# A change to a kernel

A Trainium2 kernel in raw Bass. Each change is traced through the code before it is run; then its result is given, and at the end why.

## The inputs

From the reference program:

~~~python
D_MODEL = 1024
BATCH = 1
SEQ = 512
DEPTH = 2
S5_WIDTH = D_MODEL // 2
S5_GROUP_CH = 16
S5_GROUPS = S5_WIDTH // S5_GROUP_CH
S5_STATE = 64
LRU_WIDTH = D_MODEL // 2
LRU_BLOCKS = 8
LRU_BLOCK_DIM = LRU_WIDTH // LRU_BLOCKS
CONV_WIDTH = 4
RG_C = 8.0
EVEN_IN = S5_WIDTH + 2 * LRU_WIDTH
EVEN_OUT = S5_WIDTH + LRU_WIDTH
MLA_HEADS = 8
Q_LORA = 384
KV_LORA = 256
NOPE_DIM = 128
ROPE_DIM = 64
V_DIM = 128
QK_DIM = NOPE_DIM + ROPE_DIM
MLA_IN = Q_LORA + KV_LORA + ROPE_DIM
ROPE_THETA = 10000.0
Q_BLOCK = 128
N_GROUPS = 8
EXPERTS_PER_GROUP = 8
N_EXPERTS = N_GROUPS * EXPERTS_PER_GROUP
TOP_K = 2
D_EXPERT = 256
MOE_BLOCK = 128
N_EVEN = (DEPTH + 1) // 2
N_ODD = DEPTH // 2
RMS_EPS = 1e-6
NEG_INF = -1e30
kernel_name = "hybrid_s5_rglru_mla_hmoe"
~~~

The reference program's inputs, by name, type and shape:

~~~text
x: float32 [1, 512, 1024]
positions: int32 [1, 512]
ev_norm: float32 [1, 1024]
ev_w_in: float32 [1, 1024, 1536]
s5_lambda_re: float32 [1, 32, 64]
s5_lambda_im: float32 [1, 32, 64]
s5_log_dt: float32 [1, 32]
s5_b_re: float32 [1, 32, 64, 16]
s5_b_im: float32 [1, 32, 64, 16]
s5_c_re: float32 [1, 32, 16, 64]
s5_c_im: float32 [1, 32, 16, 64]
s5_d: float32 [1, 32, 16]
s5_glu_w: float32 [1, 512, 512]
s5_glu_b: float32 [1, 512]
lru_conv_w: float32 [1, 4, 512]
lru_conv_b: float32 [1, 512]
lru_wa: float32 [1, 8, 64, 64]
lru_ba: float32 [1, 512]
lru_wi: float32 [1, 8, 64, 64]
lru_bi: float32 [1, 512]
lru_lambda: float32 [1, 512]
ev_w_out: float32 [1, 1024, 1024]
od_norm: float32 [1, 1024]
mla_w_in: float32 [1, 1024, 704]
mla_cq_norm: float32 [1, 384]
mla_ckv_norm: float32 [1, 256]
mla_w_uq: float32 [1, 384, 1536]
mla_w_ukv: float32 [1, 256, 2048]
mla_q_norm: float32 [1, 192]
mla_k_norm: float32 [1, 192]
mla_w_o: float32 [1, 1024, 1024]
ffn_norm: float32 [2, 1024]
moe_w_group: float32 [2, 1024, 8]
moe_b_group: float32 [2, 8]
moe_w_expert: float32 [2, 1024, 64]
moe_b_expert: float32 [2, 64]
moe_w1: float32 [2, 64, 1024, 256]
moe_w3: float32 [2, 64, 1024, 256]
moe_w2: float32 [2, 64, 256, 1024]
~~~

## The kernel

This version passes the check below. Parts that the changes do not touch are left out, as marked.

~~~python
import math
import concourse.bass as bass
from concourse import mybir
from contextlib import ExitStack
import numpy as np
F32 = mybir.dt.float32
I32 = mybir.dt.int32
ALU = mybir.AluOpType
ACT = mybir.ActivationFunctionType
AX = mybir.AxisListType
P = 128
D = 1024
T = 512
TC = T // P
KC = D // P
W5 = 512
MT = W5 // P
NS5 = 16
LC = 4
NC = T // LC
H = 8
QL, KVL, NOPE, ROPE, VD = 384, 256, 128, 64, 128
QK = NOPE + ROPE
MLA_IN = QL + KVL + ROPE
ATT_SCALE = 1.0 / math.sqrt(QK)
NG, EG = 8, 8
NE = NG * EG
DE = 256
FC = DE // P
CAP = 32
ROWS = 4 * CAP
HEAVY = 8
STATIC = 6
OVMAX = 2 * T // CAP - 1
NOROW = 8 * T
FAR = 1048576.0
EPS = 1e-6
ROUND = 12582912.0
TWO_PI = 2.0 * math.pi
# ... lines 40 to 42 left out
RING = 4
def strips(block):
    if block < 2:
        return [(64 * g, 64, 2 * block + g) for g in range(2)]
    if block < 6:
        return [(64 * g, 64, 2 * block + 2 + g) for g in range(2)]
    if block == 6:
        return [(32 * g, 32, r) for g, r in enumerate((4, 5, 14, 15))]
    return [(32 * g, 32, 4 * block - 12 + g) for g in range(4)]
ORDER = [0, 1, 6] + [b for i in range(4) for b in (2 + i, 7 + 3 * i, 8 + 3 * i, 9 + 3 * i)]
NP = len(ORDER)
NBLK = NP
TIMES = [(p, r) for p, b in enumerate(ORDER) for _, _, r in strips(b)]
WHEN = {r: t for t, (p, r) in enumerate(TIMES)}
PASS_AT = [p for p, r in TIMES]
C_ID, C_UP, C_ONE, C_ID2, C_MASK = 0, 128, 256, 384, 448
C_T, C_I, C_DESC, C_INVF = 576, 1088, 1120, 1128
C_LATE, C_ROW, C_WIDE, C_ID8, C_PIX = 1160, 1224, 1288, 1352, 1360
C_END = 1361
# ... lines 62 to 81 left out
        np.float32(10000.0), np.arange(0, ROPE, 2, dtype=np.float32) / np.float32(ROPE), dtype=np.float32)
    return c
def hybrid_decoder(nc, a, out):
    ctx = ExitStack()
    with ctx:
        def sb(name, shape, dt=F32):
            return ctx.enter_context(nc.sbuf_tensor(name, shape, dt))
        def sem(name):
            return ctx.enter_context(nc.semaphore(name))
# ... lines 91 to 103 left out
        ps = ctx.enter_context(nc.psum_tensor("ps", [P, 8, 512], F32))
# ... lines 105 to 111 left out
        def small(n):
            s = smalls[:, spot[0]:spot[0] + n]
            spot[0] += n
            assert spot[0] <= 922
            return s
# ... lines 117 to 121 left out
        hrow = [nc.dram_tensor(f"hrow{l}", [T, D], F32, kind="Internal").ap() for l in range(2)]
# ... lines 123 to 139 left out
        def vlink(ins):
            chain["v"] += 1
            ins.then_inc(s_v, 1)
            nc.vector.wait_ge(s_v, chain["v"])
        def glink(ins):
            chain["g"] += 1
            ins.then_inc(s_g, 1)
            nc.gpsimd.wait_ge(s_g, chain["g"])
        def alink(ins):
            chain["a"] += 1
            ins.then_inc(s_a, 1)
            nc.scalar.wait_ge(s_a, chain["a"])
        V, S, G, TE = nc.vector, nc.scalar, nc.gpsimd, nc.tensor
        junk = [r3[:, 0:1024]] + 3 * [scr[:, 0:1024]]
        s_xr = sem("s_xr")
        s_x = [sem(f"s_x{c}") for c in range(TC)]
        xready = [lambda c: (s_x[c], 16), lambda c: (s_xr, 2 * c + 2),
                  lambda c: (s_ca, 8 * (NP - 1) + 2 * c + 2), lambda c: (s_xr, 8 + 2 * c + 2)]
        def nbank(n, c):
            return 2 * ((0, 1, 2, 3), (0, 1, 3, 2), (0, 2, 1, 3), (0, 1, 3, 2))[n][c]
        def norm_sums(n):
            for c in range(TC):
                S.wait_ge(*xready[n](c))
                S.activation(junk[n], x[:, c, :], ACT.Square, accum_out=ssq[:, c:c + 1]).then_inc(s_ssq, 1)
                S.wait_ge(s_ssq, TC * n + c + 1)
                S.activation(root[:, c:c + 1], ssq[:, c:c + 1], ACT.Sqrt, bias=eps, scale=1.0 / D)\
                    .then_inc(s_root, 1)
        def norm_scalar(n):
            for c in range(TC):
                S.wait_ge(s_tr, TC * n + c + 1)
                S.activation(hT[:, 0:4, c * P:(c + 1) * P],
                             ps[:, nbank(n, c), :].rearrange("p (k t) -> p k t", k=4), ACT.Copy).then_inc(s_eva, 1)
        def norm_rows(n, c):
            V.wait_ge(s_root, TC * n + c + 1)
            vlink(V.reciprocal(rstd[:, c:c + 1], root[:, c:c + 1]))
            if c == 0:
                V.wait_ge(s_gain, 16 * (n + 1))
            V.scalar_tensor_tensor(h[:, c, :], x[:, c, :], rstd[:, c:c + 1], gain[:, :],
                                   ALU.mult, ALU.mult).then_inc(s_h, 1)
        def norm_vector(n, rows):
            for c in rows:
                V.wait_ge(s_tr, TC * n + c + 1)
                V.tensor_copy(hT[:, 4:8, c * P:(c + 1) * P],
                              ps[:, nbank(n, c) + 1, :].rearrange("p (k t) -> p k t", k=4)).then_inc(s_evv, 1)
        def norm_transposes(n, c):
            TE.wait_ge(s_h, TC * n + c + 1)
            hs = h[:, c, :].rearrange("p (q k) -> p k q", k=KC)
            for k in range(KC):
                last = TE.transpose(ps[:, nbank(n, c) + k // 4, (k % 4) * P:(k % 4 + 1) * P], hs[:, k, :], ident)
            last.then_inc(s_tr, 1)
        def norm_tensor(n):
            for c in range(TC):
                norm_transposes(n, c)
            TE.wait_ge(s_eva, TC * (n + 1))
            TE.wait_ge(s_evv, TC * (n + 1))
        r0 = ring[0][:, :, :].rearrange("p a b -> p (a b)")
        HC = T * NS5 // LC // 2
        def by_group(v):
            return v.rearrange("p (s c) -> p s c", s=NS5)
# ... lines 199 to 215 left out
        XW = T + 3
# ... lines 217 to 270 left out
        XH, TT = 16, 18
        def even_tensor():
# ... lines 273 to 278 left out
            def project(w, m, bank):
                for k in range(KC):
                    last = TE.matmul(ps[:, bank, :], w[:, k, m * P:(m + 1) * P], hT[:, k, :],
                                     start=k == 0, stop=k == KC - 1)
                last.then_inc(s_pj, 1)
# ... lines 284 to 312 left out
            def toeplitz(q, bank):
                for g in range(4):
                    s = 4 * q + g
                    for b in range(2):
                        for i in range(LC):
                            last = TE.matmul(ps[32 * i:32 * i + 32, bank, g * P + 32 * i:(g + 1) * P], b0[b][:, s, :],
                                             wc[b][:, s, 0:LC - i, :].rearrange("p j n -> p (j n)"),
                                             start=g == 0 and b == 0, stop=g == 3 and b == 1)
                last.then_inc(s_s5p, 1)
# ... lines 322 to 345 left out
            def out_lru(n):
                for k in range(MT):
                    TE.matmul(ps[:, 4 + (n + 2) % 4, :], gT[:, k, (n // 2) * P:(n // 2 + 1) * P],
                              wout0[n % 2][:, MT + k, :], start=k == 0, stop=False)
# ... lines 350 to 381 left out
            for n in range(8):
                if n >= 4:
                    TE.wait_ge(s_xr, n - 3)
                    out_lru(n)
                for k in range(MT):
# ... lines 387 to 389 left out
        def outproj_tensor(lhs):
            for n in range(8):
                if n < 2:
                    TE.wait_ge(s_wb[n], 32)
                if n >= 4:
                    TE.wait_ge(s_xr, 8 + n - 3)
                for k in range(KC):
                    last = TE.matmul(ps[:, 4 + (n + 2) % 4, :], lhs(k, n // 2), wout[n % 2][:, k, :],
                                     start=k == 0, stop=k == KC - 1)
                last.then_inc(s_op, 1)
        def outproj_vector(layer):
            for n in range(8):
                V.wait_ge(s_op, 8 * layer + n + 1)
                xs = x[:, n // 2, (n % 2) * 512:(n % 2 + 1) * 512]
                V.tensor_tensor(xs, ps[:, 4 + (n + 2) % 4, :], xs, ALU.add).then_inc(s_xr, 1)
                if n in (2, 4, 6):
                    norm_rows(1 + 2 * layer, n // 2 - 1)
            norm_vector(1 + 2 * layer, [0])
            norm_rows(1 + 2 * layer, 3)
            norm_vector(1 + 2 * layer, [1, 2, 3])
        def even_scalar_dt():
            S.activation(tables[:, 0:1], eps, ACT.Exp)
            S.wait_ge(s_id, 48)
            S.activation(s5q[0], ldt, ACT.Exp).then_inc(s_pra, 1)
            S.activation(tables[:, 1:2], eps, ACT.Sqrt)
        def phase_tables():
            S.wait_ge(s_ph, 1)
            S.activation(tabs, ph, ACT.Sin, scale=math.pi).then_inc(s_sn, 1)
            alink(S.activation(tk, ph, ACT.Abs))
            S.activation(tk, tk, ACT.Sin, scale=-math.pi, bias=halfpi).then_inc(s_sn, 1)
            S.wait_ge(s_sn, 1)
            S.activation(tabc, tabs, ACT.Square).then_inc(s_sn, 1)
        def even_scalar():
# ... lines 423 to 443 left out
            for n in range(2 * MT):
                S.wait_ge(s_s5p, UTE + n + 1)
                S.activation(wb[n // MT][:, (n % MT) * T:(n % MT + 1) * T], ps[:, ((4, 0)[n // MT] + n % MT), :],
                             ACT.Copy).then_inc(s_s5e, 1)
            S.activation(tables[:, 2:3], eps, ACT.Sigmoid)
            S.wait_ge(s_wc, 2)
# ... lines 450 to 480 left out
        def toep_out(q, bank):
            S.wait_ge(s_s5p, TT + q + 1)
            src = ps[:, bank, :].rearrange("p (s n) -> p s n", s=4)
            for i in range(LC):
                r = slice(32 * i, 32 * i + 32)
                S.activation(toep[r, 4 * q:4 * q + 4, 32 * i:P], src[r, :, 32 * i:P], ACT.Copy)\
                    .then_inc(s_te, 1)
        def lru_out(m):
            S.wait_ge(s_pj, m + 1)
            if m == 0:
                S.wait_ge(s_xpad, 1)
            S.activation(xT[:, m, 3:3 + T], ps[:, 4 + m, :], ACT.Copy).then_inc(s_pje, 1)
        def tt(o, p, q, op):
            vlink(V.tensor_tensor(o, p, q, op))
        def ts(o, p, s1, op1, s2=None, op2=None):
            if s2 is None:
                vlink(V.tensor_scalar(o, p, s1, None, op1))
            else:
                vlink(V.tensor_scalar(o, p, s1, s2, op1, op2))
        def stt(o, p, s, q, op1, op2):
            vlink(V.scalar_tensor_tensor(o, p, s, q, op1, op2))
# ... lines 502 to 527 left out
        def each_power(v):
            return v[:, :, None, :].to_broadcast([P, NS5, LC + 1, 16])
        def each_row(v):
            return v[:, :, :, None].to_broadcast([P, NS5, LC + 1, 16])
        def phases():
            V.wait_ge(s_con, 16)
            tcb = tcount[:, None, 0:NC].to_broadcast([P, NS5, NC])
            tt(by_group(ph), tcb, rho_hi[:, :, None].to_broadcast([P, NS5, NC]), ALU.mult)
            ts(tk, ph, ROUND, ALU.add)
            ts(tk, tk, -ROUND, ALU.add)
            tt(ph, ph, tk, ALU.subtract)
            tt(by_group(tk), tcb, rho_lo[:, :, None].to_broadcast([P, NS5, NC]), ALU.mult)
            tt(ph, ph, tk, ALU.add)
            V.nop().then_inc(s_ph, 1)
# ... lines 542 to 593 left out
            def up(v, j):
                return v[:, :, j:j + 1].to_broadcast([P, NS5, 16])
# ... lines 596 to 619 left out
            def conv(m):
                V.wait_ge(s_pje, m + 1)
                if m == 0:
                    V.wait_ge(s_s5p, UTE)
                ts(xfT[m], xT[:, m, 3:3 + T], convw[3][:, m:m + 1], ALU.mult, pcol["conv_b"][:, m:m + 1], ALU.add)
                for j in range(3):
                    ins = V.scalar_tensor_tensor(xfT[m], xT[:, m, j:j + T], convw[j][:, m:m + 1], xfT[m],
                                                 ALU.mult, ALU.add)
                    if j < 2:
                        vlink(ins)
                ins.then_inc(s_conv, 1)
# ... lines 631 to 658 left out
                def part(v, lo, hi):
                    return by_group(v)[:, 8 * hf:8 * hf + 8, lo:hi]
# ... lines 661 to 719 left out
        HW = MLA_IN // 2
# ... lines 721 to 740 left out
        SBANK = (0, 1, 2, 7)
# ... lines 742 to 778 left out
        UBANK = (0, 1, 4, 5, 2, 6, 3, 7)
        UNITS = []
# ... lines 781 to 785 left out
        def unit(kind, c, n):
            return UNITS.index((kind, c, n))
        def copied(u):
            return s_qa, u + 1
        def odd_tensor():
# ... lines 791 to 835 left out
            NHD = H * TC
            for g in range(NHD // 2 + 3):
                if g < NHD // 2:
# ... lines 839 to 846 left out
                    for n in (2 * g, 2 * g + 1):
                        r = slice(64 * (n % 2), 64 * (n % 2) + 64)
                        TE.matmul(ps[:, SBANK[n % 4], 0:nk], qTr[r, n % H // 2, cc], kTr[r, n % H // 2, 0:nk],
                                  start=False, stop=True).then_inc(s_sc, 1)
                for m in (2 * g - 4, 2 * g - 3):
                    if 0 <= m < NHD:
# ... lines 853 to 872 left out
        def odd_ctrans(c):
            TE.wait_ge(s_cn, c + 1)
            for k in range(5):
                last = TE.transpose(ps[:, c + 4 * (k // 4), (k % 4) * P:(k % 4 + 1) * P],
                                    cbuf[:, k * P:(k + 1) * P], ident)
            last.then_inc(s_ct, 1)
        def odd_scalar():
# ... lines 880 to 899 left out
            def keys_root(c):
                S.wait_ge(s_hs, 3 * c + 3)
                S.activation(hroot, hss, ACT.Sqrt, bias=eps, scale=1.0 / QK).then_inc(s_hr, 1)
            kvs = 0
            for u, (kind, c, n) in enumerate(UNITS):
                bank = ps[:, UBANK[u % 8], :]
                S.wait_ge(s_q, u + 1)
                if kind == "q":
                    if c >= 2 and n == 0:
                        S.wait_ge(s_q, unit("t", c - 2, 5) + 1)
                    S.activation(qif[c % 2][:, n * 512:(n + 1) * 512], bank, ACT.Copy).then_inc(s_qa, 1)
                    if n == 2:
                        S.wait_ge(*copied(u))
# ... lines 913 to 933 left out
                if n < 2:
                    S.activation(qTn[:, 4 * n:4 * n + 4, cc], src, ACT.Copy, scale=gnq).then_inc(s_qa, 1)
                elif n in (3, 4):
                    S.activation(kTn[:, 4 * (n - 3):4 * (n - 3) + 4, cc], src, ACT.Copy, scale=gnk).then_inc(s_qa, 1)
                else:
                    S.activation((qTr, kTr)[n // 3][:, :, cc], src, ACT.Copy).then_inc(s_qa, 1)
                if n == 1 and c + 1 < TC:
                    keys_root(c + 1)
            for n in range(H * TC + 4):
# ... lines 943 to 950 left out
                if m >= 0:
                    nk = (m // H + 1) * P
                    S.wait_ge(s_pt, m + 1)
                    if m >= 4:
                        S.wait_ge(s_o, m - 3)
                    S.activation(pT[m % 4][:, 0:nk], ps[:, 3 + m % 2, 0:nk], ACT.Copy).then_inc(s_pte, 1)
        def odd_vector():
            V.tensor_copy(posf, posi[:, :]).then_inc(s_ang0, 1)
# ... lines 959 to 969 left out
            def gains(g, i):
                return g[:, None, i * half:(i + 1) * half].to_broadcast([P, TC, half])
# ... lines 972 to 993 left out
            for c in range(TC):
# ... lines 995 to 997 left out
                for n in range(4):
# ... lines 999 to 1004 left out
                    src = ps[:, UBANK[u % 8], :].rearrange("p (h d) -> p h d", h=2)
                    V.tensor_copy(k_[:, 2 * n:2 * n + 2, :], src[:, :, 0:NOPE]).then_inc(s_qv, 1)
                def turn(t):
                    return t[:, c:c + 1, :].to_broadcast([P, H, half])
                t1, t2 = q_[:, :, NOPE:NOPE + half], q_[:, :, NOPE + half:QK]
# ... lines 1010 to 1078 left out
        hid = scr[:, 2432:2432 + DE]
        hidT = scr[:, 2688:2688 + FC * ROWS].rearrange("p (f s) -> p f s", f=FC)
        ovw = R2[0:1, :].rearrange("p (i e) -> p i e", i=16)
        gmx, v1, v2, pg, g12, tm, vd = small(4), small(4), small(4), small(4), small(8), small(4), small(4)
# ... lines 1083 to 1088 left out
        xin = [regb[:, 1024:2048], R]
        back = regb[:, 2048:2560].rearrange("p (c t) -> p c t", c=TC)
        yo = regb[:, 3072:4096]
        hot_s = regb[:, 2048:3072].rearrange("p (j s) -> p j s", j=8)
        oh0 = regb[:, 3072:3584].rearrange("p (c s) -> p c s", c=TC)
        hot_b = regb[:, 3584:3584 + 8 * NBLK].rearrange("p (j b) -> p j b", j=8)
        hot_v = [regb[:, 3744 + 160 * i:3744 + 160 * i + 8 * NBLK].rearrange("p (j b) -> p j b", j=8) for i in range(2)]
        XR = 2 * CAP
        xhot = R[:, 0:TC * XR].rearrange("p (c s) -> p c s", c=TC)
        xhotg = R[:, 256:256 + TC * XR].rearrange("p (c s) -> p c s", c=TC)
        xxtr = R[:, 512:1024].rearrange("p (k s) -> p k s", k=KC)
        xback = R2[0:XR, 0:512].rearrange("p (c t) -> p c t", c=TC)
        xtmp = R2[:, 512:768].rearrange("p (c s) -> p c s", c=TC)
        xtmp2 = R2[:, 768:1024].rearrange("p (c s) -> p c s", c=TC)
        xhid = R2[0:XR, 512:768]
        xhidT = R2[:, 768:768 + FC * XR].rearrange("p (f s) -> p f s", f=FC)
        xyo = regb[0:XR, 3072:4096]
        w13 = [ring[b][:, 0:2, :] for b in range(RING)]
        w13 += [v.rearrange("p (a n) -> p a n", a=2) for v in (wbuf[:, 0:4096], extra[:, :])]
        w2 = [ring[b][:, 2, :] for b in range(RING)] + [wbuf[:, 4096:6144], wbuf[:, 6144:8192]]
        SLOTS = len(w2)
        TURNS = [len(range(b, NE, SLOTS)) for b in range(SLOTS)]
        def turn(l, t):
            return TURNS[t % SLOTS] * l + t // SLOTS + 1
        def strip_slots(q):
            return [(slice(at, at + n), WHEN[r]) for at, n, r in strips(ORDER[q])]
        s_rw = sem("s_rw")
        s_lg = sem("s_lg")
        s_gu = sem("s_gu")
        s_re = sem("s_re")
        s_rt = sem("s_rt")
        s_rc = sem("s_rc")
        s_hst = sem("s_hst")
        s_oh0, s_fr, s_fre = sem("s_oh0"), sem("s_fr"), sem("s_fre")
        s_hot, s_tab, s_dst = sem("s_hot"), sem("s_tab"), sem("s_dst")
        s_ec, s_er, s_el = sem("s_ec"), sem("s_er"), sem("s_el")
        s_xi = [sem(f"s_xi{j}") for j in range(2)]
        s_xtp, s_xte = sem("s_xtp"), sem("s_xte")
        s_up, s_si, s_ac = sem("s_up"), sem("s_si"), sem("s_ac")
        s_ht, s_hte = sem("s_ht"), sem("s_hte")
        s_sel = sem("s_sel")
        s_dn, s_ye = sem("s_dn"), sem("s_ye")
        s_cb, s_ca = sem("s_cb"), sem("s_ca")
        s_ov = sem("s_ov")
        s_ow = [sem(f"s_ow{l}") for l in range(2)]
        s_ostep = [sem(f"s_ostep{l}") for l in range(2)]
        s_w13 = [sem(f"s_w13{b}") for b in range(SLOTS)]
        s_w2 = [sem(f"s_w2{b}") for b in range(SLOTS)]
        s_gate, s_gate4 = sem("s_gate"), sem("s_gate4")
        def keep_clock(n):
            for _ in range(n):
                TE.matmul(ps[:, 7, :], ident, tcount, start=True, stop=True)
        def route_tensor(l):
            n = 1 + 2 * l
            norm_transposes(n, 0)
            norm_transposes(n, 1)
# ... lines 1145 to 1147 left out
            def logits(c):
                TE.wait_ge(s_eva, TC * n + c + 1)
                TE.wait_ge(s_evv, TC * n + c + 1)
                if c == 0:
                    TE.matmul(lg, ident, rbias[:, None, :].to_broadcast([P, TC, 72]), start=True, stop=False)
                for k in range(KC):
                    last = TE.matmul(lg[:, c, :], hT[:, k, c * P:(c + 1) * P], rwb[:, k, :],
                                     start=False, stop=c == TC - 1 and k == KC - 1)
                return last
            logits(0)
# ... lines 1158 to 1163 left out
            rk = ps[:, 4, 0:TC * NE]
            TE.matmul(rk, tri, mm[:, :, :], start=True, stop=False)
            for b in range(TC - 1):
                last = TE.matmul(rk[:, (b + 1) * NE:TC * NE], ones, mm[:, b:b + 1, :].to_broadcast([P, TC - 1 - b, NE]),
# ... lines 1168 to 1179 left out
        def places_tensor(l):
            for i in range(2):
                TE.wait_ge(s_hot, 2 * l + i + 1)
                for j in range(8):
                    last = TE.matmul(ps[:, 6 - i, 0:NBLK], hot_s[:, j, :], hot_v[i][:, j, :], start=j == 0, stop=j == 7)
                last.then_inc(s_tab, 1)
            TE.wait_ge(s_ec, l + 1)
            TE.matmul(ps[0:1, 7, 0:NE], ecol[0:NE, :], ident[0:NE, 0:NE], start=True, stop=True).then_inc(s_er, 1)
        def first_max(oneh, val, best):
            vlink(V.reduce_max(best, val, AX.X))
            tt(t8, val, best[:, :, None].to_broadcast([P, TC, 8]), ALU.is_equal)
            tt(t8, t8, con[:, C_DESC:C_DESC + 8][:, None, :].to_broadcast([P, TC, 8]), ALU.mult)
            vlink(V.reduce_max(tm, t8, AX.X))
            tt(oneh, t8, tm[:, :, None].to_broadcast([P, TC, 8]), ALU.is_equal)
        def of_choice(out, src):
            ohb = oh[:, :, :, None].to_broadcast([P, TC, NG, EG])
            tt(wk[:, :, :].rearrange("p c (g e) -> p c g e", g=NG), src, ohb, ALU.mult)
            vlink(V.reduce_sum(u8, wk[:, :, :].rearrange("p c (g e) -> p c e g", g=NG), AX.X))
            tt(j8, o12, u8[:, None, :, :].to_broadcast([P, 2, TC, EG]), ALU.mult)
            vlink(V.reduce_sum(out, j8.rearrange("p j c e -> p (j c) e"), AX.X))
        def by_expert(v):
            return v.rearrange("p (g e) -> p g e", g=NG)[:, None, :, :].to_broadcast([P, TC, NG, EG])
# ... lines 1202 to 1272 left out
        def gates(l):
            V.wait_ge(s_re, 2 * l + 2)
            vlink(V.reduce_sum(pg, t8e, AX.X))
            vlink(V.reciprocal(pg, pg))
            ts(v2, v1, 1.0, ALU.add)
            vlink(V.reciprocal(v2, v2))
            tt(g12[:, 0:4], pg, v2, ALU.mult)
            tt(g12[:, 4:8], g12[:, 0:4], v1, ALU.mult)
        def gated_places(l):
            V.tensor_tensor(hot_v[1], hot_b, g12[:, :, None].to_broadcast([P, 8, NBLK]), ALU.mult).then_inc(s_hot, 1)
        def expert_list(l):
            ts(eqt, turn_of[0:NE, :], con[0:NE, C_PIX:C_PIX + 1], ALU.is_equal)
            tt(eqt, eqt, tcount[0:NE, 0:NE], ALU.mult)
            V.reduce_sum(ecol[0:NE, :], eqt, AX.X).then_inc(s_ec, 1)
        def tables_vector(l):
            V.wait_ge(s_tab, 2 * l + 1)
            V.tensor_scalar(blkidx[:, :], ps[:, 6, 0:NBLK], float(NOROW), None, ALU.add).then_inc(s_dst, 1)
            ts(tokf, ps[:, 6, 0:NBLK], float(NOROW), ALU.add)
            V.wait_ge(s_tab, 2 * l + 2)
            vlink(V.tensor_copy(gatef, ps[:, 5, 0:NBLK]))
            V.wait_ge(s_er, l + 1)
            V.tensor_copy(elist[:, :], ps[0:1, 7, 0:NE]).then_inc(s_el, 1)
        def pick(n):
            q = n % NP
            b = ORDER[q]
            if q:
                V.wait_ge(s_cb, 8 * n)
            V.tensor_scalar(back.rearrange("p c t -> p (c t)"), tcount, tokf[:, b:b + 1], gatef[:, b:b + 1],
                            ALU.is_equal, ALU.mult).then_inc(s_sel, 1)
        def extra_places(l):
            ts(ovb, cnts, 1.0 / CAP, ALU.mult, -(CAP + 1) / (2.0 * CAP), ALU.add)
            ts(ovb, ovb, ROUND, ALU.add)
            ts(ovb, ovb, -ROUND, ALU.add)
            tt(ovb, ovb, wide, ALU.subtract)
            ts(ovb, ovb, 0.0, ALU.max)
            vlink(V.tensor_tensor_scan(ovs, ones[:, 0:NE], ovb, 0.0, ALU.mult, ALU.add))
            tt(ovb, ovs, ovb, ALU.subtract)
            of_choice(ov8, by_expert(ovb))
            stt(ov8, ov8, float(CAP), over8, ALU.mult, ALU.add)
            stt(ovd, ov8, -float(CAP), far8, ALU.add, ALU.add)
            ts(ovd, ovd, -FAR, ALU.add)
        def extra_counts(l):
            for i in range(2):
                tt(ovw[:, :, :], ovs[0:1, None, :].to_broadcast([1, 16, NE]),
                   con[0:1, C_I + 16 * i:C_I + 16 * (i + 1)][:, :, None].to_broadcast([1, 16, NE]), ALU.is_le)
                vlink(V.reduce_sum(ovf[0:1, 16 * i:16 * (i + 1)], ovw[:, :, :], AX.X))
            ts(ovf[0:1, 0:32], ovf[0:1, 0:32], float(NE - 1), ALU.min)
            ts(ovf[0:1, 32:33], ovs[0:1, NE - 1:NE], 0.5, ALU.mult, 0.25, ALU.add)
            ts(ovf[0:1, 32:33], ovf[0:1, 32:33], ROUND, ALU.add)
            ts(ovf[0:1, 32:33], ovf[0:1, 32:33], -ROUND, ALU.add)
            vlink(V.tensor_copy(ovi[0:1, :], ovf[0:1, :]))
            V.nop().then_inc(s_ov, 1)
        def route_scalar(l):
            S.wait_ge(s_gu, l + 1)
            S.activation(t8e, t8, ACT.Exp).then_inc(s_re, 1)
            S.activation(v1, vd, ACT.Exp).then_inc(s_re, 1)
            S.wait_ge(s_fr, l + 1)
            S.activation(xin[0], ps[:, 2:4, :].rearrange("p b n -> p (b n)"), ACT.Copy).then_inc(s_fre, 1)
        def h_block(c, k):
            return h[:, c, :].rearrange("p (q k) -> p k q", k=KC)[:, k, :]
        def xin_block(j, k):
            return xin[j].rearrange("p (q k) -> p k q", k=KC)[:, k, :]
        def up_weights(b, k):
            return w13[b].rearrange("p a (k f) -> p k a f", k=KC)[:, k, :, :]
        def hid_block(v, f):
            return v.rearrange("p (q f) -> p f q", f=FC)[:, f, :]
        SUMS = (3, 4, 6, 7)
        def gather(n):
            l, q = n // NP, n % NP
            if q > 1:
                G.wait_ge(s_xtp, 2 * (n - 1))
            b = ORDER[q]
            G.indirect_dma_start(xin[q % 2], None, hrow[l], bass.IndirectOffsetOnAxis(ap=blkidx[:, b:b + 1], axis=0),
                                 bounds_check=T - 1, oob_is_err=False).then_inc(s_xi[q % 2], 16)
        def moe_gpsimd(l):
            G.wait_ge(s_hst, 64 * l + 64)
            G.wait_ge(s_dst, l + 1)
            for q in range(1, NP):
                gather(NP * l + q)
        def te_rows(n):
            l, q = n // NP, n % NP
            if q:
                TE.wait_ge(s_xi[q % 2], 16 * (NP // 2 * l + (q + 1) // 2))
                TE.wait_ge(s_xte, 2 * n)
            else:
                TE.wait_ge(s_fre, l + 1)
            for k in range(KC):
                last = TE.transpose(ps[:, k // 4, (k % 4) * ROWS:(k % 4 + 1) * ROWS], xin_block(q % 2, k), ident)
                if k % 4 == 3:
                    last.then_inc(s_xtp, 1)
        def te_up(n):
            l, q = n // NP, n % NP
            TE.wait_ge(s_xte, 2 * n + 2)
            for r, t in strip_slots(q):
                TE.wait_ge(s_w13[t % SLOTS], 32 * turn(l, t))
            if q:
                TE.wait_ge(s_ac, n)
            for k in range(KC):
                for r, t in strip_slots(q):
                    last = TE.matmul(ps[r, 2, :], xtr[:, k, r], up_weights(t % SLOTS, k),
                                     start=k == 0, stop=k == KC - 1)
            last.then_inc(s_up, 1)
        def te_hidden(n):
            TE.wait_ge(s_ac, n + 1)
            if n:
                TE.wait_ge(s_hte, n)
            for f in range(FC):
                last = TE.transpose(ps[:, 5, f * ROWS:(f + 1) * ROWS], hid_block(hid, f), ident)
            last.then_inc(s_ht, 1)
        def te_down(n):
            l, q = n // NP, n % NP
            TE.wait_ge(s_hte, n + 1)
            for r, t in strip_slots(q):
                TE.wait_ge(s_w2[t % SLOTS], 16 * turn(l, t))
            if n:
                TE.wait_ge(s_ca, 8 * n)
            for nh in range(2):
                for f in range(FC):
                    at = f * D + nh * 512
                    for r, t in strip_slots(q):
                        last = TE.matmul(ps[r, 6 + nh, :], hidT[:, f, r], w2[t % SLOTS][:, at:at + 512],
                                         start=f == 0, stop=f == FC - 1)
                last.then_inc(s_dn, 1)
        def te_combine(n):
            TE.wait_ge(s_ye, 2 * n + 2)
            TE.wait_ge(s_sel, n + 1)
            for i in range(8):
                if 8 * n + i > 3:
                    TE.wait_ge(s_ca, 8 * n + i - 3)
                TE.matmul(ps[:, SUMS[i % 4], :], back[:, i // 2, :], yo[:, (i % 2) * 512:(i % 2 + 1) * 512],
                          start=True, stop=True).then_inc(s_cb, 1)
        def moe_tensor(l):
            te_rows(NP * l)
            places_tensor(l)
            for q in range(NP):
                n = NP * l + q
                te_up(n)
                if 0 < q < NP - 1:
                    te_combine(n - 1)
                if q < NP - 1:
                    te_rows(n + 1)
                te_hidden(n)
                te_down(n)
                if q >= NP - 2:
                    te_combine(n)
                if q == NP - 2:
                    extra_tensor(l, overflow(TE, l))
        def moe_scalar(l):
            def rows(n):
                S.wait_ge(s_xtp, 2 * n + 2)
                if n:
                    S.wait_ge(s_up, n)
                S.activation(xtr[:, 4:8, :].rearrange("p k s -> p (k s)"), ps[:, 1, :], ACT.Copy).then_inc(s_xte, 1)
            def gate(n):
                S.wait_ge(s_up, n + 1)
                if n:
                    S.wait_ge(s_ht, n)
                S.activation(hid, ps[:, 2, 0:DE], ACT.Silu).then_inc(s_si, 1)
            def yout(n):
                S.wait_ge(s_dn, 2 * n + 2)
                if n:
                    S.wait_ge(s_cb, 8 * n)
                S.activation(yo[:, 512:1024], ps[:, 7, :], ACT.Copy).then_inc(s_ye, 1)
            rows(NP * l)
            for q in range(NP):
                n = NP * l + q
                gate(n)
                if q < NP - 1:
                    rows(n + 1)
                yout(n)
                if q == NP - 2:
                    extra_scalar(l, overflow(S, l))
        def added(n, i):
            V.wait_ge(s_cb, 8 * n + i + 1)
            xs = x[:, i // 2, (i % 2) * 512:(i % 2 + 1) * 512]
            V.tensor_tensor(xs, ps[:, SUMS[i % 4], :], xs, ALU.add).then_inc(s_ca, 1)
        def moe_vector(l):
            def rows(n):
                V.wait_ge(s_xtp, 2 * n + 1)
                if n:
                    V.wait_ge(s_up, n)
                V.tensor_copy(xtr[:, 0:4, :].rearrange("p k s -> p (k s)"), ps[:, 0, :]).then_inc(s_xte, 1)
            def gated(n):
                V.wait_ge(s_si, n + 1)
                V.tensor_tensor(hid, hid, ps[:, 2, DE:2 * DE], ALU.mult).then_inc(s_ac, 1)
            def hidden(n):
                V.wait_ge(s_ht, n + 1)
                if n:
                    V.wait_ge(s_dn, 2 * n)
                V.tensor_copy(hidT.rearrange("p f s -> p (f s)"), ps[:, 5, 0:FC * ROWS]).then_inc(s_hte, 1)
            def yout(n):
                V.wait_ge(s_dn, 2 * n + 1)
                if n:
                    V.wait_ge(s_cb, 8 * n)
                V.tensor_copy(yo[:, 0:512], ps[:, 6, :]).then_inc(s_ye, 1)
            def all_added(n):
                if n:
                    V.wait_ge(s_ca, 8 * n)
                for c in range(TC):
                    added(n, 2 * c)
                    added(n, 2 * c + 1)
                    if n == NP - 1 and c:
                        norm_rows(2, c - 1)
            rows(NP * l)
            tables_vector(l)
            pick(NP * l)
            for q in range(NP):
                n = NP * l + q
                gated(n)
                if 0 < q < NP - 1:
                    all_added(n - 1)
                if q < NP - 1:
                    rows(n + 1)
                hidden(n)
                yout(n)
                if 0 < q:
                    pick(n)
                if q == 0:
                    extra_places(l)
                if q == 1:
                    extra_counts(l)
                if q >= NP - 2:
                    all_added(n)
                if q == NP - 2:
                    extra_vector(l, overflow(V, l))
            if l == 0:
                norm_vector(2, [0])
                norm_rows(2, 3)
                norm_vector(2, [1, 2, 3])
        def up_weights_load(b, w, e, s):
            for n, name in enumerate(("moe_w1", "moe_w3")):
                src = a[name][w][bass.ds(e, 1), :, :].rearrange("a (p k) f -> p (a k f)", k=KC)
                nc.sync.dma_start(w13[b][:, n, :], src).then_inc(s, 16)
        def down_weights_load(b, w, e, s):
            src = a["moe_w2"][w][bass.ds(e, 1), :, :].rearrange("a (p k) f -> p (a k f)", k=FC)
            nc.sync.dma_start(w2[b], src).then_inc(s, 16)
        def up_load(l, e):
            up_weights_load(e % SLOTS, l, e, s_w13[e % SLOTS])
        def down_load(l, e):
            down_weights_load(e % SLOTS, l, e, s_w2[e % SLOTS])
        def moe_sync(l):
            SP = nc.sync
            SP.wait_ge(s_el, l + 1)
            for q in range(NP):
                todo = []
                for t in range(STATIC, NE):
                    if PASS_AT[t] == q:
                        r = TIMES[t][1]
                        e = SP.value_load(elist[0:1, r:r + 1], min_val=0, max_val=NE - 1)
                        todo.append((t, e))
                for t, e in todo:
                    SP.wait_ge(s_up, NP * l + PASS_AT[t - SLOTS] + 1)
                    up_weights_load(t % SLOTS, l, e, s_w13[t % SLOTS])
                for t, e in todo:
                    SP.wait_ge(s_dn, 2 * (NP * l + PASS_AT[t - SLOTS]) + 2)
                    down_weights_load(t % SLOTS, l, e, s_w2[t % SLOTS])
        OG, OT, OX, OUP, OSI, OAC, OHT, OHE, ODN, OYE = range(1, 11)
        STEPS = 18
        OVPAIR = (OVMAX + 1) // 2
        def overflow(eng, l):
            eng.wait_ge(s_ov, l + 1)
            return eng.value_load(ovi[0:1, 32:33], min_val=0, max_val=OVPAIR)
        def extra_blocks(eng, l, nov, body):
            n = NP * l + NP - 2
            with eng.If(0 < nov):
                if eng is TE:
                    eng.wait_ge(s_xte, 2 * n + 4)
                    eng.wait_ge(s_ca, 8 * n + 8)
                with eng.Fori(0, OVPAIR) as i:
                    with eng.If(i < nov):
                        body(i)
        def extra_tensor(l, nov):
            st = s_ostep[l]
            def body(i):
                TE.wait_ge(st, STEPS * i + OG)
                TE.sem_inc(s_gate4, 1)
                for c in range(TC):
                    TE.transpose(ps[0:XR, 4, c * P:(c + 1) * P], xhotg[:, c, :], ident)
                for k in range(KC):
                    for c in range(TC):
                        last = TE.matmul(ps[:, k // 4, (k % 4) * ROWS:(k % 4) * ROWS + XR], h_block(c, k), xhot[:, c, :],
                                         start=k % 4 == 0 and c == 0, stop=k % 4 == 3 and c == TC - 1)
                last.then_inc(st, 1)
                TE.wait_ge(st, STEPS * i + OX)
                TE.sem_inc(s_gate4, 1)
                TE.wait_ge(s_ow[l], 96 * (i + 1))
                TE.sem_inc(s_gate4, 1)
                for k in range(KC):
                    for g in range(2):
                        r = slice(CAP * g, CAP * (g + 1))
                        last = TE.matmul(ps[r, 2, :], xxtr[:, k, r], up_weights(4 + g, k),
                                         start=k == 0, stop=k == KC - 1)
                last.then_inc(st, 1)
                TE.wait_ge(st, STEPS * i + OAC)
                TE.sem_inc(s_gate4, 1)
                for f in range(FC):
                    last = TE.transpose(ps[:, 5, f * XR:(f + 1) * XR], hid_block(xhid, f), ident[0:XR, 0:XR])
                last.then_inc(st, 1)
                TE.wait_ge(st, STEPS * i + OHE)
                TE.sem_inc(s_gate4, 1)
                for nh in range(2):
                    for f in range(FC):
                        for g in range(2):
                            r = slice(CAP * g, CAP * (g + 1))
                            at = f * D + nh * 512
                            last = TE.matmul(ps[r, 6 + nh, :], xhidT[:, f, r], w2[4 + g][:, at:at + 512],
                                             start=f == 0, stop=f == FC - 1)
                last.then_inc(st, 1)
                for c in range(TC):
                    TE.wait_ge(st, STEPS * i + OYE + 2 * c)
                    TE.sem_inc(s_gate4, 1)
                    for nh in range(2):
                        last = TE.matmul(ps[:, 6 + nh, :], xback[:, c, :], xyo[:, nh * 512:(nh + 1) * 512],
                                         start=True, stop=True)
                    last.then_inc(st, 1)
                TE.wait_ge(st, STEPS * i + STEPS)
                TE.sem_inc(s_gate4, 1)
            extra_blocks(TE, l, nov, body)
        def extra_scalar(l, nov):
            st = s_ostep[l]
            def body(i):
                S.wait_ge(st, STEPS * i + OUP)
                S.activation(xhid, ps[0:XR, 2, 0:DE], ACT.Silu).then_inc(st, 1)
            extra_blocks(S, l, nov, body)
        def extra_vector(l, nov):
            st = s_ostep[l]
            def body(i):
                tc4 = tcount[:, None, 0:XR].to_broadcast([P, TC, XR])
                def each(v, j):
                    return v[:, TC * j:TC * (j + 1)][:, :, None].to_broadcast([P, TC, XR])
                xlink(l, V.tensor_tensor(xhot, tc4, each(ovd, 0), ALU.is_equal), i, 0)
                xlink(l, V.tensor_tensor(xtmp, tc4, each(ovd, 1), ALU.is_equal), i, 1)
                xlink(l, V.tensor_tensor(xhotg, xhot, each(g12, 0), ALU.mult), i, 2)
                xlink(l, V.tensor_tensor(xtmp2, xtmp, each(g12, 1), ALU.mult), i, 3)
                xlink(l, V.tensor_tensor(xhotg, xhotg, xtmp2, ALU.add), i, 4)
                xlink(l, V.tensor_tensor(xhot, xhot, xtmp, ALU.add), i, 5)
                xlink(l, V.tensor_scalar(ovd, ovd, -float(XR), None, ALU.add), i, 6)
                V.nop().then_inc(st, 1)
                V.wait_ge(st, STEPS * i + OT)
                for b in range(2):
                    V.tensor_copy(xxtr[:, 4 * b:4 * b + 4, :],
                                  ps[:, b, :].rearrange("p (k s) -> p k s", k=4)[:, :, 0:XR])
                V.tensor_copy(xback.rearrange("p c t -> p (c t)"), ps[0:XR, 4, :]).then_inc(st, 1)
                V.wait_ge(st, STEPS * i + OSI)
                V.tensor_tensor(xhid, xhid, ps[0:XR, 2, DE:2 * DE], ALU.mult).then_inc(st, 1)
                V.wait_ge(st, STEPS * i + OHT)
                V.tensor_copy(xhidT.rearrange("p f s -> p (f s)"), ps[:, 5, 0:FC * XR]).then_inc(st, 1)
                V.wait_ge(st, STEPS * i + ODN)
                V.tensor_copy(xyo, ps[0:XR, 6:8, :].rearrange("p b n -> p (b n)")).then_inc(st, 1)
                for c in range(TC):
                    V.wait_ge(st, STEPS * i + OYE + 2 * c + 1)
                    V.tensor_tensor(x[:, c, :], ps[:, 6:8, :].rearrange("p b n -> p (b n)"), x[:, c, :], ALU.add)\
                        .then_inc(st, 1)
            extra_blocks(V, l, nov, body)
        s_xl = [sem(f"s_xl{l}") for l in range(2)]
        def xlink(l, ins, i, at):
            ins.then_inc(s_xl[l], 1)
            V.wait_ge(s_xl[l], 7 * i + at + 1)
        def extra_sync(l):
            SP = nc.sync
            nov = overflow(SP, l)
            with SP.If(0 < nov):
                SP.wait_ge(s_dn, 2 * (NP * l + NP - 2) + 2)
                with SP.Fori(0, OVPAIR) as i:
                    with SP.If(i < nov):
                        for g in range(2):
                            e = SP.value_load(ovi[0:1, bass.ds(2 * i + g, 1)], min_val=0, max_val=NE - 1)
                            up_weights_load(4 + g, l, e, s_ow[l])
                            down_weights_load(4 + g, l, e, s_ow[l])
                        SP.wait_ge(s_ostep[l], STEPS * (i + 1))
                        SP.sem_inc(s_gate, 1)
        NPAR = 2
        block = ctx.enter_context(nc.Block())
        @block.sync
        def _(sp):
# ... lines 1648 to 1675 left out
            wv = a["mla_w_in"].rearrange("(p k) n -> p k n", k=KC)
            sp.wait_ge(s_dn, 2 * (NP - 1))
            sp.dma_start(wuq, a["mla_w_uq"].rearrange("(k p) n -> p k n", p=P)).then_inc(s_win, 16)
            sp.dma_start(win[1], wv[:, :, HW:2 * HW]).then_inc(s_win, 16)
# ... lines 1680 to 1703 left out
        def _(g):
            def row_gain(n):
                if n:
                    g.wait_ge(s_h, TC * n)
                g.dma_start(gain[:, :], a["p_norms"][n:n + 1, :].to_broadcast([P, D])).then_inc(s_gain, 16)
            def router(l):
                src = a["moe_w_group"][l].rearrange("(p k) n -> p k n", k=KC)
                g.dma_start(rwb[:, :, 0:8], src).then_inc(s_rw, 16)
                src = a["moe_w_expert"][l].rearrange("(p k) n -> p k n", k=KC)
                g.dma_start(rwb[:, :, 8:72], src).then_inc(s_rw, 16)
                g.dma_start(rbias[:, :], a["p_rbias"][l:l + 1, :].to_broadcast([P, 72])).then_inc(s_rw, 16)
            row_gain(0)
# ... lines 1716 to 1737 left out
        def _(act):
            act.dma_start(s5p, a["p_s5"]).then_inc(s_id, 16)
            act.dma_start(chp, a["p_ch"]).then_inc(s_id, 16)
            act.wait_ge(s_eps, 1)
            even_scalar_dt()
            norm_sums(0)
            norm_scalar(0)
            even_scalar()
            norm_sums(1)
            for l in range(2):
                norm_scalar(1 + 2 * l)
                for c in range(TC):
                    act.wait_ge(s_h, TC * (2 * l + 1) + c + 1)
                    act.dma_start(hrow[l][c * P:(c + 1) * P, :], h[:, c, :]).then_inc(s_hst, 16)
                route_scalar(l)
                moe_scalar(l)
                if l:
                    for c in range(TC):
                        act.wait_ge(s_ca, 8 * (2 * NP - 1) + 2 * c + 2)
                        act.dma_start(out[c * P:(c + 1) * P, :], x[:, c, :]).then_inc(s_out, 16)
                else:
                    norm_sums(2)
                if l == 0:
                    norm_scalar(2)
                    act.wait_ge(s_pos, 96)
                    odd_scalar()
                    norm_sums(3)
        @block.vector
        def _(v):
            v.memset(eps, EPS)
            vlink(v.memset(halfpi, math.pi / 2))
            v.nop().then_inc(s_eps, 1)
            even_vector_rates()
            for c in range(TC - 1):
                norm_rows(0, c)
            norm_vector(0, [0])
            norm_rows(0, TC - 1)
            norm_vector(0, [1, 2, 3])
            phases()
# ... lines 1777 to 1784 left out
        def _(t):
            t.wait_ge(s_id, 48)
            norm_tensor(0)
            even_tensor()
            for l in range(2):
                route_tensor(l)
                moe_tensor(l)
                if l == 0:
                    norm_tensor(2)
                    odd_tensor()
def kernel(**inputs):
# ... lines 1796 to 1798 left out
    def states(v):
        v = v.reshape((NS5, 2, 64) + v.shape[2:])
        return np.moveaxis(v, 0, 2).reshape((P, NS5) + v.shape[3:])
    def channels(v):
        return v.reshape(MT, P).T
    ldt = np.broadcast_to(g["s5_log_dt"][0][:, None], (32, 64))
    arr = {
# ... lines 1806 to 1821 left out
        "p_dskip": np.tile(g["s5_d"][0].reshape(NS5, 32).T, (LC, 1)),
# ... lines 1823 to 1831 left out
    for name, v in arr.items():
        v = np.ascontiguousarray(v)
        arrays[f"in_{name}"] = v
        aps[name] = nc.dram_tensor(f"in_{name}", v.shape, mybir.dt.from_np(v.dtype), kind="ExternalInput").ap()
    out = nc.dram_tensor("out_0", (T, D), F32, kind="ExternalOutput").ap()
# ... lines 1837 to 1840 left out
~~~

## The check

Each version is built for the chip and then run in the instruction-level simulator with its race detector on. The run must end, and the outputs must be finite and agree with the reference within bounds. A version can fail by a data race, a semaphore race, a deadlock, NaN or inf, wrong values, a read of memory that it has not written, or a refusal by the build. The simulator fills memory that was never written with NaN and refuses most reads of bytes that still belong to an earlier tile.

## Change 1, to the kernel above

~~~diff
--- before.py
+++ after.py
@@ -154,7 +154,7 @@
         s_xr = sem("s_xr")
         s_x = [sem(f"s_x{c}") for c in range(TC)]
         xready = [lambda c: (s_x[c], 16), lambda c: (s_xr, 2 * c + 2),
-                  lambda c: (s_ca, 8 * (NP - 1) + 2 * c + 2), lambda c: (s_xr, 8 + 2 * c + 2)]
+                  lambda c: (s_ca, 8 * (NP - 1) + c + 5), lambda c: (s_xr, 8 + 2 * c + 2)]
         def nbank(n, c):
             return 2 * ((0, 1, 2, 3), (0, 1, 3, 2), (0, 2, 1, 3), (0, 1, 3, 2))[n][c]
         def norm_sums(n):
@@ -1107,7 +1107,7 @@
         w13 += [v.rearrange("p (a n) -> p a n", a=2) for v in (wbuf[:, 0:4096], extra[:, :])]
         w2 = [ring[b][:, 2, :] for b in range(RING)] + [wbuf[:, 4096:6144], wbuf[:, 6144:8192]]
         SLOTS = len(w2)
-        TURNS = [len(range(b, NE, SLOTS)) for b in range(SLOTS)]
+        TURNS = [len(range(b, NE - 4, SLOTS)) for b in range(SLOTS)]
         def turn(l, t):
             return TURNS[t % SLOTS] * l + t // SLOTS + 1
         def strip_slots(q):
@@ -1129,6 +1129,8 @@
         s_sel = sem("s_sel")
         s_dn, s_ye = sem("s_dn"), sem("s_ye")
         s_cb, s_ca = sem("s_cb"), sem("s_ca")
+        s_wl = [[sem(f"s_wl{l}{nh}") for nh in range(2)] for l in range(2)]
+        s_yl = [[sem(f"s_yl{l}{nh}") for nh in range(2)] for l in range(2)]
         s_ov = sem("s_ov")
         s_ow = [sem(f"s_ow{l}") for l in range(2)]
         s_ostep = [sem(f"s_ostep{l}") for l in range(2)]
@@ -1364,7 +1366,7 @@
             l, q = n // NP, n % NP
             TE.wait_ge(s_xte, 2 * n + 2)
             for r, t in strip_slots(q):
-                TE.wait_ge(s_w13[t % SLOTS], 32 * turn(l, t))
+                TE.wait_ge(s_w13[t % SLOTS], 32 * (len(range(t % SLOTS, NE, SLOTS)) * l + t // SLOTS + 1))
             if q:
                 TE.wait_ge(s_ac, n)
             for k in range(KC):
@@ -1382,11 +1384,14 @@
         def te_down(n):
             l, q = n // NP, n % NP
             TE.wait_ge(s_hte, n + 1)
-            for r, t in strip_slots(q):
-                TE.wait_ge(s_w2[t % SLOTS], 16 * turn(l, t))
+            if q < NP - 1:
+                for r, t in strip_slots(q):
+                    TE.wait_ge(s_w2[t % SLOTS], 16 * turn(l, t))
             if n:
                 TE.wait_ge(s_ca, 8 * n)
             for nh in range(2):
+                if q == NP - 1:
+                    TE.wait_ge(s_wl[l][nh], 64)
                 for f in range(FC):
                     at = f * D + nh * 512
                     for r, t in strip_slots(q):
@@ -1394,13 +1399,22 @@
                                          start=f == 0, stop=f == FC - 1)
                 last.then_inc(s_dn, 1)
         def te_combine(n):
-            TE.wait_ge(s_ye, 2 * n + 2)
+            TE.wait_ge(s_ye, 2 * (n - n // NP) + 2)
             TE.wait_ge(s_sel, n + 1)
             for i in range(8):
                 if 8 * n + i > 3:
                     TE.wait_ge(s_ca, 8 * n + i - 3)
                 TE.matmul(ps[:, SUMS[i % 4], :], back[:, i // 2, :], yo[:, (i % 2) * 512:(i % 2 + 1) * 512],
                           start=True, stop=True).then_inc(s_cb, 1)
+        LAST = (3, 4, 0, 1, 2, 5, 6, 7)
+        def te_combine_last(l):
+            n = NP * l + NP - 1
+            TE.wait_ge(s_sel, n + 1)
+            for nh in range(2):
+                TE.wait_ge(s_yl[l][nh], 1)
+                for c in range(TC):
+                    TE.matmul(ps[:, LAST[4 * nh + c], :], back[:, c, :], yo[:, nh * 512:(nh + 1) * 512],
+                              start=True, stop=True).then_inc(s_cb, 1)
         def moe_tensor(l):
             te_rows(NP * l)
             places_tensor(l)
@@ -1413,8 +1427,10 @@
                     te_rows(n + 1)
                 te_hidden(n)
                 te_down(n)
-                if q >= NP - 2:
+                if q == NP - 2:
                     te_combine(n)
+                if q == NP - 1:
+                    te_combine_last(l)
                 if q == NP - 2:
                     extra_tensor(l, overflow(TE, l))
         def moe_scalar(l):
@@ -1432,7 +1448,8 @@
                 S.wait_ge(s_dn, 2 * n + 2)
                 if n:
                     S.wait_ge(s_cb, 8 * n)
-                S.activation(yo[:, 512:1024], ps[:, 7, :], ACT.Copy).then_inc(s_ye, 1)
+                last = n % NP == NP - 1
+                S.activation(yo[:, 512:1024], ps[:, 7, :], ACT.Copy).then_inc(s_yl[l][1] if last else s_ye, 1)
             rows(NP * l)
             for q in range(NP):
                 n = NP * l + q
@@ -1464,15 +1481,23 @@
                 V.wait_ge(s_dn, 2 * n + 1)
                 if n:
                     V.wait_ge(s_cb, 8 * n)
-                V.tensor_copy(yo[:, 0:512], ps[:, 6, :]).then_inc(s_ye, 1)
+                last = n % NP == NP - 1
+                V.tensor_copy(yo[:, 0:512], ps[:, 6, :]).then_inc(s_yl[l][0] if last else s_ye, 1)
             def all_added(n):
                 if n:
                     V.wait_ge(s_ca, 8 * n)
                 for c in range(TC):
                     added(n, 2 * c)
                     added(n, 2 * c + 1)
-                    if n == NP - 1 and c:
-                        norm_rows(2, c - 1)
+            def last_added():
+                n = NP * l + NP - 1
+                V.wait_ge(s_ca, 8 * n)
+                for i in range(8):
+                    V.wait_ge(s_cb, 8 * n + i + 1)
+                    xs = x[:, i % 4, (i // 4) * 512:(i // 4 + 1) * 512]
+                    V.tensor_tensor(xs, ps[:, LAST[i], :], xs, ALU.add).then_inc(s_ca, 1)
+                    if l == 0 and i > 4:
+                        norm_rows(2, i - 5)
             rows(NP * l)
             tables_vector(l)
             pick(NP * l)
@@ -1491,8 +1516,10 @@
                     extra_places(l)
                 if q == 1:
                     extra_counts(l)
-                if q >= NP - 2:
+                if q == NP - 2:
                     all_added(n)
+                if q == NP - 1:
+                    last_added()
                 if q == NP - 2:
                     extra_vector(l, overflow(V, l))
             if l == 0:
@@ -1506,6 +1533,9 @@
         def down_weights_load(b, w, e, s):
             src = a["moe_w2"][w][bass.ds(e, 1), :, :].rearrange("a (p k) f -> p (a k f)", k=FC)
             nc.sync.dma_start(w2[b], src).then_inc(s, 16)
+        def down_half_load(b, w, e, nh, s):
+            src = a["moe_w2"][w][bass.ds(e, 1), :, nh * 512:(nh + 1) * 512].rearrange("a (p k) f -> p (a k) f", k=FC)
+            nc.sync.dma_start(w2[b].rearrange("p (k f) -> p k f", k=FC)[:, :, nh * 512:(nh + 1) * 512], src).then_inc(s, 16)
         def up_load(l, e):
             up_weights_load(e % SLOTS, l, e, s_w13[e % SLOTS])
         def down_load(l, e):
@@ -1514,6 +1544,7 @@
             SP = nc.sync
             SP.wait_ge(s_el, l + 1)
             for q in range(NP):
+                n = NP * l + q
                 todo = []
                 for t in range(STATIC, NE):
                     if PASS_AT[t] == q:
@@ -1523,9 +1554,17 @@
                 for t, e in todo:
                     SP.wait_ge(s_up, NP * l + PASS_AT[t - SLOTS] + 1)
                     up_weights_load(t % SLOTS, l, e, s_w13[t % SLOTS])
-                for t, e in todo:
-                    SP.wait_ge(s_dn, 2 * (NP * l + PASS_AT[t - SLOTS]) + 2)
-                    down_weights_load(t % SLOTS, l, e, s_w2[t % SLOTS])
+                if q < NP - 1:
+                    for t, e in todo:
+                        SP.wait_ge(s_dn, 2 * (NP * l + PASS_AT[t - SLOTS]) + 2)
+                        down_weights_load(t % SLOTS, l, e, s_w2[t % SLOTS])
+                else:
+                    SP.wait_ge(s_dn, 2 * (n - 1))
+                    for nh in range(2):
+                        for i, (t, e) in enumerate(todo):
+                            if i == 2 and nh == 0:
+                                SP.wait_ge(s_dn, 2 * n)
+                            down_half_load(t % SLOTS, l, e, nh, s_wl[l][nh])
         OG, OT, OX, OUP, OSI, OAC, OHT, OHE, ODN, OYE = range(1, 11)
         STEPS = 18
         OVPAIR = (OVMAX + 1) // 2
@@ -1753,7 +1792,7 @@
                 moe_scalar(l)
                 if l:
                     for c in range(TC):
-                        act.wait_ge(s_ca, 8 * (2 * NP - 1) + 2 * c + 2)
+                        act.wait_ge(s_ca, 8 * (2 * NP - 1) + c + 5)
                         act.dma_start(out[c * P:(c + 1) * P, :], x[:, c, :]).then_inc(s_out, 16)
                 else:
                     norm_sums(2)
~~~

### Trace

1. The hunks in order.
- `xready[2]`: threshold becomes `8 * (NP - 1) + c + 5` on `s_ca`.
- `TURNS`: counts `range(b, NE - 4, SLOTS)`.
- New semaphores `s_wl[l][nh]`, `s_yl[l][nh]`, eight in all.
- `te_up`: the old turn count is written out for `s_w13`.
- `te_down`: the last pass waits on `s_wl[l][nh]` at 64, once per half.
- `te_combine`: `s_ye` threshold `2 * (n - n // NP) + 2`; new `te_combine_last` on banks `LAST = (3, 4, 0, 1, 2, 5, 6, 7)`.
- `moe_tensor`, both `yout`s, `last_added`, the calls in `moe_vector`: routing of the last pass.
- `down_half_load` and the last-pass branch of `moe_sync`.
- Output DMA wait on `s_ca`.

2. Pass and slot numbers. `ORDER` has 3 + 16 = 19 entries, so NP = 19. Blocks 0 to 5 give 12 strips, block 6 gives 4, blocks 7 to 18 give 48: 64 in all. Pass 18 is block 18, t = 60..63, slots 0, 1, 2, 3. Pass 17 is t = 56..59, slots 2, 3, 4, 5. Pass 16 is t = 52..55, slots 4, 5, 0, 1.

3. Does `turn` still match `s_w2`? With t below 60, each slot gets `len(range(b, 60, 6))` = 10 loads per layer. Layer 0, t = 54: threshold 16 * 10 = 160, the tenth load. Layer 1, t = 0: 16 * 11 = 176, the eleventh. t = 59 in layer 1 gives 16 * 20 = 320. Pass 18 no longer increments `s_w2`, so this agrees.

4. `s_w13` still receives every load. The written-out count is 11 for slots 0 to 3 and 10 for 4 and 5, the old `TURNS`. Layer 1, t = 0 waits 32 * 12, after 11 earlier turns. Equal to the old value.

5. Can the half loads overwrite weights in use? For t = 60, 61 the former users are t = 54, 55 in pass 16. Its `te_down` leaves `s_dn` at 2 * 17 = 34 in layer 0, and `SP.wait_ge(s_dn, 2 * (n - 1))` with n = 18 is 34. For t = 62, 63 the users are t = 56, 57 in pass 17, which leaves 36; `i == 2 and nh == 0` waits `2 * n` = 36. The nh = 1 loads come later on the same issuing queue, after both waits. Layer 1, n = 37: 72 and 74, and pass 36 leaves 74. Closed.

6. Shapes and layout. Source: one expert, 256 rows, 512 columns, as p, (a k), f = [128, 2, 512]. The group `(a k)` has a of size 1, and the existing `(a k f)` already groups such an a. Destination: `w2[b]` of 2048 split k = 2, f = 1024, sliced to 512: [128, 2, 512]. The matmul reads `at = f * D + nh * 512`, which is exactly half nh of row f. Runs are 2 KiB with no cast or transpose, legal from SP, with few descriptors.

7. Completion of the halves. Four DMAs increment `s_wl[l][nh]` by 16, and the wait is for 64, the full total. The Trainium skill's DMA page says intermediate values tell nothing about which bytes landed and that DMAs sharing a semaphore are risky; only the grand total is waited for here. Each layer has its own pair, so no threshold is met by another layer's increments. PE reading half 0 while half 1 lands touches different bytes.

8. `s_ye`. Passes 0..17 give 36 in layer 0. `te_combine(17)` waits 36. n = 19: 2 * 18 + 2 = 38, met by both `yout(19)` increments. n = 36: 2 * 35 + 2 = 72 = 36 + 36. The last pass increments `s_yl[l][0]` from Vector and `s_yl[l][1]` from Scalar, each once, each waited at 1. In both functions `l` is the enclosing argument.

9. Banks of `te_combine_last`, with n = 18.
- Banks 3, 4: earlier sums were read by Vector; `TE.wait_ge(s_ca, 8 * n)` in `te_down` covers all adds of pass 17. The extra block's use of bank 4 ends at its `STEPS` wait.
- Banks 0, 1: `te_rows(18)` results were read by `rows(18)` on Vector and Scalar; `te_up` waits `s_xte` 2n + 2. The extra block's writes there were copied out before its chain ended.
- Bank 2: read by Silu, then by `gated`; `te_hidden` waits `s_ac` n + 1, and `gated` waited on `s_si`.
- Bank 5: read by `hidden`; `te_down` waits `s_hte` n + 1.
- Banks 6, 7: read by the two `yout`s. They are written only in the nh = 1 loop, after both `s_yl` waits. For nh = 0 none of banks 2, 5, 6, 7 is touched, so Scalar may still be reading bank 7.
Each matmul has `start=True, stop=True` into its own bank, so no accumulation state is shared.

10. Does the consumer agree? `last_added` i reads `LAST[i]` into `x[:, i % 4, (i // 4) * 512 ...]`; the producer writes `LAST[4 * nh + c]` from `back[:, c, :]` and half nh. i = 0: c 0, half 0, bank 3. i = 5: c 1, half 1, bank 5. i = 7: c 3, half 1, bank 7. Increment counts on `s_cb` and `s_ca` stay at 8 per pass, so later thresholds hold. `back` comes from `pick(18)`, before `last_added`, and `s_sel` n + 1 is waited for.

11. When is a row of x final? Row c ends at i = 4 + c, when `s_ca` is 8 * 18 + c + 5. That is `xready[2]`, and with 37 in place of 18 the output wait. The first half, i = c, is earlier on the same ordered engine. `norm_rows(2, i - 5)` at i = 5, 6, 7 handles rows 0, 1, 2; its `s_root` wait follows Scalar's read of the finished row, which also orders Vector's own reads after its writes. Row 3 follows in the `if l == 0:` tail.

12. Could the new norm position deadlock? Vector at i = 5 waits for `s_root` 9. Scalar reaches `norm_sums(2)` after `yout(18)`, which needs only `s_dn` 38. PE's second half needs `s_wl[0][1]`, which needs only `s_dn` 36. No one waits for Vector's later adds; banks are all distinct, so PE does not stall. Closed.

13. Next use of the banks: `norm_transposes(2, c)` writes banks 0,1; 4,5; 2,3; 6,7. Row 0: `s_ca` offset 5 means i ≤ 4 is done, and banks 0, 1 are i = 2, 3. Row 1: offset 6, so bank 5 (i = 5) and bank 4 (i = 1) are free. Row 2: banks 2, 3 are i = 4, 0. Row 3: offset 8, so 6 and 7 are free. Bank 5 is safe even without the changed threshold, since `norm_rows(2, 1)`, whose `s_h` the row-1 transposes wait for, follows the i = 5 add on Vector. Scalar then reads 0, 4, 2, 6 after `norm_sums(2)`, which needs all eight adds.

14. Overflow: `extra_scalar`, `extra_tensor` and `extra_vector` run at q = 17, before pass 18 uses anything new. Extra loads write slots 4 and 5, while half loads write 0 to 3. The new SP waits reach no further than the old 36. The layer-1 static loads in the sync block are left out; the number of `s_dn` increments is unchanged, so any `s_dn` threshold there keeps its meaning. The semaphore total cannot be formed; eight more are added to it.

15. Weighing: no printed line yields a fault. The riskiest new access is the matmul into bank 5 and its add, followed by the row-1 transposes; `s_ca` at `8 * (NP - 1) + c + 5` closes it through `s_root` and `s_h`. What remains is in unseen static loads. The forecast is a pass.

Verdict before the run: it passes the check (chance of passing: 89 in 100).

### Result

The version passed the check. It also gave the right result on a Trainium2 chip.

## Why change 1 passed

A near version failed with a data race:

~~~text
RaceCondition: Single-core race (core 0)
READ(ring0) without proper synchronization with prior op WRITE(ring0) that updates s_w130 to 384, but this READ only waited on s_w130 >= 352. The prior op is SDMA packets on HWDGE queue of SP (qSPDynamicHW) engines 0,1,2,3,4,5,6,7,8,9,10,11,12,13,14,15 (#215 on engine 0).
Prior Instruction I-1238 :  SP DMACopy out=[dt.float32@ring0_set+2048:[[6144, 128], [1, 2048]]] in=[dt.float32@in_moe_w3_set+16777216:[[2048, 128], [1, 2048]]] queue=qSPDynamicHW mode=Copy oob_is_err=True cce_op=AluOpType.bypass single_packet=False ant_dge_precooked=True  update:S[s_w130]+=16
[cut]
~~~

From that version to this one:

~~~diff
--- before.py
+++ after.py
@@ -1367,5 +1367,5 @@
             TE.wait_ge(s_xte, 2 * n + 2)
             for r, t in strip_slots(q):
-                TE.wait_ge(s_w13[t % SLOTS], 32 * turn(l, t))
+                TE.wait_ge(s_w13[t % SLOTS], 32 * (len(range(t % SLOTS, NE, SLOTS)) * l + t // SLOTS + 1))
             if q:
                 TE.wait_ge(s_ac, n)
~~~

`TURNS` now counts `range(b, NE - 4, SLOTS)`, so every slot has 10 turns per layer. That suits `s_w2`, because the last pass's down weights go to `s_wl`. The up weights did not move: all 64 strips per layer still load through `s_w13[t % SLOTS]`, giving slots 0 to 3 eleven loads each. The rewritten `te_up` wait keeps this right by counting `len(range(t % SLOTS, NE, SLOTS))`.

For layer 1, t = 0, the passing wait is 32 * (11 + 0 + 1) = 384. The near version used `32 * turn(l, t)`, which is 32 * (10 + 0 + 1) = 352. That value is reached when layer 0's eleven loads are complete, before layer 1's first load is. The message states this pair: a read of `ring0` waited on `s_w130 >= 352`, while the `moe_w3` load takes it to 384. The source offset 16777216 equals 64 * 1024 * 256, the start of layer 1's weights.

The deciding rule comes from the code and the message. The Trainium skill's DMA page agrees that only the full increment shows that data landed. In the kernel before the change, `TURNS` used NE, so `TURNS` held 11 for slots 0 to 3 and the shared formula was correct.

The trace in hindsight. The forecast was right. Step 4 decided it, with 32 * 12 = 384 after 11 earlier turns, the exact count that the near version missed. Step 12 is false in three places. It says `yout(18)` "needs only `s_dn` 38", but `S.wait_ge(s_cb, 8 * n)` also asks for 144. It says `s_wl[0][1]` "needs only `s_dn` 36", but SP first waits on `s_up` up to 18. It says "No one waits for Vector's later adds", but `xready[2]` makes Scalar wait for the adds i = 6 and 7 before it reads rows 2 and 3, as step 13 itself says. The first two extra waits are met by earlier work, and `s_root` 9 needs only row 0, whose adds end at i = 4, so the absence of a deadlock stands. The remaining counts recompute. Step 14 leaned on left-out loads in the sync block, and its semaphore total was not formed; the build and run settle both for this version.

To carry over. When one stream of loads moves to another semaphore and a shared turn count is shortened for it, recount every other wait that uses that count, at the first turn of the second layer.
